# A change to a kernel

A Trainium2 kernel in raw Bass. Each change is traced through the code before it is run; then its result is given, and at the end why.

## The inputs

From the reference program:

~~~python
D_MODEL = 1024
BATCH = 1
SEQ = 512
DEPTH = 1
DEC_BATCH = 8
DEC_SEQ = 1
PAST_LEN = 4096
PAGE_SIZE = 128
D_A = D_MODEL
D_B = D_MODEL
N_MEM = 256
N_XHEADS = 4
D_XHEAD = D_MODEL // N_XHEADS
D_X = N_XHEADS * D_XHEAD
N_BRANCH = 3
K_A = 3
K_B = 31
D_FF = -(-8 * D_MODEL // (3 * 256)) * 256
SPLIT_SIZES = (D_A, D_A, D_A, D_B, D_B, D_X, N_BRANCH * D_MODEL)
D_IN = sum(SPLIT_SIZES)
EPS = 1e-6
kernel_name = "gated_branch_conv_xattn_decoder_step"
_drawn_inputs = setup_inputs
def setup_inputs(seed: int = 0) -> dict:
    key = jax.random.key(seed)
    ks = jax.random.split(key, 32)
    f32 = jnp.float32
    def nrm(k, shape, scale):
        return jax.random.normal(k, shape, f32) * scale
    def gain(k, shape):
        return 1.0 + 0.05 * jax.random.normal(k, shape, f32)
    L = DEPTH
    return {
        "x_prompt": nrm(ks[0], (BATCH, SEQ, D_MODEL), 1.0),
        "x_sample": nrm(ks[1], (DEC_BATCH, DEC_SEQ, D_MODEL), 1.0),
        "mem_prompt": nrm(ks[2], (BATCH, N_MEM, D_MODEL), 1.0),
        "cache_mem_k": nrm(ks[3], (L, DEC_BATCH, N_MEM, N_XHEADS, D_XHEAD), 1.0),
        "cache_mem_v": nrm(ks[4], (L, DEC_BATCH, N_MEM, N_XHEADS, D_XHEAD), 1.0),
        "state_conv_a": nrm(ks[5], (L, DEC_BATCH, K_A - 1, D_A), 1.0),
        "state_conv_b": nrm(ks[6], (L, DEC_BATCH, K_B - 1, D_B), 1.0),
        "norm_mix": gain(ks[7], (L, D_MODEL)),
        "w_in": nrm(ks[8], (L, D_MODEL, D_IN), D_MODEL ** -0.5),
        "b_gate": nrm(ks[9], (L, N_BRANCH * D_MODEL), 0.1),
        "conv_a_w": nrm(ks[10], (L, K_A, D_A), K_A ** -0.5),
        "w_out_a": nrm(ks[11], (L, D_A, D_MODEL), D_A ** -0.5),
        "conv_b_w": nrm(ks[12], (L, K_B, D_B), K_B ** -0.5),
        "conv_b_bias": nrm(ks[13], (L, D_B), 0.1),
        "ln_b_g": gain(ks[14], (L, D_B)),
        "ln_b_b": nrm(ks[15], (L, D_B), 0.1),
        "w_out_b": nrm(ks[16], (L, D_B, D_MODEL), D_B ** -0.5),
        "norm_mem": gain(ks[17], (L, D_MODEL)),
        "w_k": nrm(ks[18], (L, D_MODEL, N_XHEADS, D_XHEAD), D_MODEL ** -0.5),
        "w_v": nrm(ks[19], (L, D_MODEL, N_XHEADS, D_XHEAD), D_MODEL ** -0.5),
        "w_out_x": nrm(ks[20], (L, D_X, D_MODEL), D_X ** -0.5),
        "w_o": nrm(ks[21], (L, D_MODEL, D_MODEL), D_MODEL ** -0.5),
        "norm_ffn": gain(ks[22], (L, D_MODEL)),
        "w_ff_gate": nrm(ks[23], (L, D_MODEL, D_FF), D_MODEL ** -0.5),
        "w_ff_up": nrm(ks[24], (L, D_MODEL, D_FF), D_MODEL ** -0.5),
        "w_ff_down": nrm(ks[25], (L, D_FF, D_MODEL), D_FF ** -0.5),
        "norm_final": gain(ks[26], (D_MODEL,)),
    }
def setup_inputs(seed=0):
    import zlib
    import numpy as np
    out = dict(_drawn_inputs(seed))
    spreads = {}
    factors = {'ln_b_g': 3.178}
    for name, (base, spread) in spreads.items():
        noise = np.random.default_rng([zlib.crc32(name.encode()), seed]).standard_normal(out[name].shape)
        drawn = base * np.exp(spread * noise) if base else spread * noise
        out[name] = __import__('jax').numpy.asarray(drawn.astype(out[name].dtype))
    for name, factor in factors.items():
        out[name] = (out[name] * factor).astype(out[name].dtype)
    return out
~~~

## The kernel

This version passes the check below. Parts that the changes do not touch are left out, as marked.

~~~python
import itertools
from contextlib import ExitStack
import numpy as np
import concourse.bass as bass
from concourse import mybir
P = 128
D = 1024
KT = D // P
TP, TS = 512, 8
TOK = TP + TS
HALF = TOK // 2
N_MEM, NH, DH = 256, 4, 256
# ... lines 13 to 15 left out
CW = 256
HK = KT // 2
# ... lines 18 to 20 left out
SLOT = PAD + TOK
SG = 2 + TOK
MA = 16
WARM = 16
COL_AB, COL_AC, COL_AX, COL_BV, COL_BG, COL_Q, COL_GATE = (n * D for n in range(7))
BR_A, BR_B, BR_X = range(3)
(R_CB, R_MIX, R_BG, R_CA, R_CBIAS, R_LNG, R_LNB, R_FFN, R_MEM, R_ALL) = (
    0, 31, 32, 35, 38, 39, 40, 41, 42, 43)
# ... lines 29 to 35 stand in the diff
        nonlocal n
        T[name] = n
        n += count
    use("gm")
    use("mem", 2)
    for c in range(8):
        use(f"kv{c}")
        if 1 <= c <= NH:
# ... lines 44 to 50 left out
    for h in range(NH):
# ... lines 52 to 61 left out
    use("c0")
    use("pt3")
    use("c1")
# ... lines 65 to 70 stand in the diff
    use("x", 16)
    use("ba", 8)
    use("ctail")
# ... lines 74 to 86 left out
def decoder_step(nc, x_prompt, x_sample, mem_prompt, cache_mem_k, cache_mem_v, state_conv_a,
# ... lines 88 to 92 left out
    ALU, ACT, AX = mybir.AluOpType, mybir.ActivationFunctionType, mybir.AxisListType
    T = number_uses()
    def chunks(w):
        return w.rearrange("(k p) n -> p k n", p=P)
    win = chunks(w_in[0])
# ... lines 98 to 101 left out
    kcache, vcache = (c[0].rearrange("s m h e -> (s m) (h e)").rearrange("(p a) c -> p a c", a=MA)
                      for c in (cache_mem_k, cache_mem_v))
    kout, vout = (o[0, 0].rearrange("m h e -> m (h e)").rearrange("(t p) c -> p t c", p=P)
                  for o in (mem_k_out, mem_v_out))
# ... lines 106 to 113 stand in the diff
    def align(off):
        return -(-off // 32) * 32
    def at(name, shape, dt, off):
        size = 4 * int(np.prod(shape[1:]))
        used[name] = off + size
        return nc.alloc_sbuf_tensor_at(name, shape, dt, offset=base + off)
    CH_B = KT * CW * 4
    o_raw, o_wh, o_wl = 0, 2 * CH_B, 4 * CH_B
    o_bh = 6 * CH_B
    ACTV = KT * TOK
# ... lines 124 to 126 left out
    o_mg = align(o_ub + 4 * (KT + 1) * SLOT)
    o_h = o_mg + 4 * ACTV
    o_sm = o_h + 4 * ACTV
    w_raw = at("w_raw", [P, 2, KT, CW], f32, o_raw)
    w_h = at("w_h", [P, 2, KT, CW], f32r, o_wh)
    w_l = at("w_l", [P, 2, KT, CW], f32r, o_wl)
# ... lines 133 to 136 left out
    xn = [part(b, 0) for b in (big_h, big_l)]
    br = [part(b, 1) for b in (big_h, big_l)]
# ... lines 139 to 141 left out
    vM = [part(b, 2, 2 * D, D, KT * N_MEM) for b in (big_h, big_l)]
    mid = [b[:, 0:FT * TOK].rearrange("p (k t) -> p k t", t=TOK) for b in (big_h, big_l)]
    mid_f = [b[:, 0:FT * TOK] for b in (big_h, big_l)]
    o_p2h, o_p2l = o_bh + 8 * ACTV, o_bl + 8 * ACTV
    x_st = at("x_st", [P, 4, D], f32, o_bh)
    xT = at("xT", [P, KT, TOK], f32, o_bl)
    nrm_2 = at("nrm_2", [P, KT, P], f32, o_p2h)
# ... lines 149 to 154 left out
    merged = at("merged", [P, KT, TOK], f32, o_mg)
# ... lines 156 to 160 left out
    par = at("par", [P, 3, P], f32, o_h)
    kv_f = at("kv_f", [P, 2, 2, CW], f32, o_h + 4 * D)
    gm_row = at("gm_row", [KT, P], f32, o_h + 8 * D)
# ... lines 164 to 170 stand in the diff
    hg = [at(f"hg_{n}", [P, KT, TOK], f32r, o_ub + 4 * ACTV * i) for i, n in enumerate("hl")]
    y_st = at("y_st", [P, 4, D], f32, o_ub)
    ys_st = at("ys_st", [TS, D], f32, o_ub + 16 * D)
# ... lines 174 to 176 left out
    sg = at("sg", [P, 2, SG], f32, o)
    p_f = at("p_f", [P, 4, N_MEM], f32, o)
    nrm_t = at("nrm_t", [P, KT, P], f32, o)
# ... lines 180 to 186 stand in the diff
    prm = at("prm", [P, R_ALL, KT], f32, o)
    o += 4 * KT * R_ALL
    ysb = at("ysb", [P, KT, TS], f32, o)
# ... lines 190 to 194 left out
    sc = at("sc", [P, NH, MA], f32, o)
    o += 256
    pT = at("pT", [P, NH, MA], f32, o)
    o += 256
    sel = at("sel", [P, TS], f32, o)
    o += 32
    ones = at("ones", [P, 8], f32, o)
    eps = ones[:, 4:5]
    o += 32
# ... lines 204 to 210 stand in the diff
    def flat(t):
        return t[:, :, :].rearrange("p a b -> p (a b)")
    prm_f, ubyb_f, merged_f, yA_f = flat(prm), flat(ubyb), flat(merged), flat(yA)
    def param(tile, row):
        if isinstance(tile, int):
# ... lines 216 to 218 left out
    with ctx:
        acc = [ctx.enter_context(nc.psum_tensor(f"acc{n}", [P, 2, 512], f32)) for n in range(4)]
        def sem(name):
            return ctx.enter_context(nc.semaphore(name))
        acc_done = sem("acc_done")
        acc_read = sem("acc_read")
        w_loaded = [sem("w_loaded0"), sem("w_loaded1")]
        w_hi = sem("w_hi")
        hi_used = sem("hi_used")
        w_neg = sem("w_neg")
        w_sub = sem("w_sub")
        w_rest = [sem("w_rest0"), sem("w_rest1")]
# ... lines 231 to 256 left out
        at_max = sem("at_max")
        at_step = sem("at_step")
        k_loaded = [sem("k_loaded0"), sem("k_loaded1")]
# ... lines 260 to 273 stand in the diff
        u_used = sem("u_used")
        ca_step = sem("ca_step")
        v_hi = sem("v_hi")
# ... lines 277 to 312 left out
        stored = sem("stored")
        block = ctx.enter_context(nc.Block())
        def halves(use):
# ... lines 316 to 324 stand in the diff
        def two(ap):
            return ap.rearrange("p (h t) -> p h t", h=2)
        def f(ap):
            return ap.bitcast(f32)
# ... lines 329 to 339 stand in the diff
                count = src.shape[0]
                sp.dma_start(stage[n][0:count, :], src).then_inc(row_in[n], 16)
# ... lines 342 to 344 left out
            sp.dma_start(w_raw[:, 0, 0:HK, :], wk[:, 0:HK, 0:CW]).then_inc(w_first, 16)
            rows(1, mem_prompt[0, P:2 * P, :])
            sp.dma_start(w_raw[:, 0, HK:KT, :], wk[:, HK:KT, 0:CW]).then_inc(w_loaded[0], 16)
            sp.wait_ge(row_in[1], 16)
            load(1, 1, wk, CW)
            sp.wait_ge(w_loaded[0], 16)
            x_rows(0)
            x_rows(1)
            load(2, 0, wk, 2 * CW)
# ... lines 354 to 356 left out
            for c in range(3, 8):
                load(c, c % 2, wk if c < 4 else wv, (c % 4) * CW)
                if c < 5:
# ... lines 360 to 375 stand in the diff
                load(C_BA + j, j % 2, win, COL_AB + j * CW)
            for j in range(8):
                load(C_A + j, j % 2, *((woa, j // 2 * CW) if j % 2 else (win, COL_GATE + BR_A * D + j // 2 * CW)))
            for j in range(4):
                load(C_GB + j, j % 2, win, COL_GATE + BR_B * D + j * CW)
            for j in range(4):
                load(C_OB + j, j % 2, wob, j * CW)
            for j in range(4):
                load(C_WO + j, j % 2, wo, j * CW)
            sp.dma_start(conv_b_sample[0, :, 0:PAD - 1, :], state_conv_b[0, :, 1:PAD, :]).then_inc(stored, 16)
            sp.dma_start(conv_a_sample[0, :, 0:1, :], state_conv_a[0, :, 1:2, :]).then_inc(stored, 16)
            with sp.Fori(0, FT // 2) as i:
                load((i, 2, C_F), 0, wfg, i * CW)
                load((i, 2, C_F + 1), 1, wfu, i * CW)
            for p in range(4):
                for g, (k0, kn) in enumerate(((0, 8), (8, 8), (16, 6))):
                    load(C_D + 3 * p + g, (3 * p + g) % 2, wfd, p * CW, k0, kn)
            sp.wait_ge(stored, 16 * 2)
            for s in range(2):
                sp.wait_ge(kv_stored[s], 16 * 4)
            sp.wait_ge(ubo_stored, 32)
            sp.wait_ge(uao_stored, 32)
            sp.wait_ge(y_out, 16 * 5)
        @block.gpsimd
        def _(pool):
# ... lines 401 to 403 left out
            nc.gpsimd.memset(st[:, :], 1.0).then_inc(stats_clear, 1)
# ... lines 405 to 407 left out
            nc.gpsimd.memset(sel[:, :], 1.0).then_inc(sel_made, 1)
            pool.wait_ge(sel_made, 1)
            nc.gpsimd.affine_select(out=sel[:, :], in_=sel[:, :], compare_op=ALU.is_ge, fill=0.0, base=0,
                                    pattern=[[-MA, TS]], channel_multiplier=1).then_inc(sel_made, 1)
# ... lines 412 to 430 stand in the diff
                act.wait_ge(acc_done, use + 1)
            def hi_part(slot):
                for s in range(2):
                    ks = slice(s * HK, (s + 1) * HK)
                    nc.scalar.activation(w_h[:, slot, ks, :], w_raw[:, slot, ks, :], ACT.Copy).then_inc(w_hi, 1)
            def negative(slot):
                nc.scalar.activation(w_l[:, slot, :, :], w_raw[:, slot, :, :], ACT.Copy, scale=-1.0).then_inc(w_neg, 1)
            def split(c, slot, last_use=None):
                act.wait_ge(w_loaded[slot], (c // 2 + 1) * 16)
# ... lines 440 to 446 stand in the diff
                act.wait_ge(w_loaded[j % 2], i * (8 * per_body) + 16 * ((c0 + j) // 2 + 1))
                act.wait_ge(hi_used, i * per_body + (c0 + j - 1))
# ... lines 449 to 454 left out
            def parameters(w, row, count, first=0):
                src = w.rearrange("r (t p) -> (r t) p", p=P)
                a = row * KT + first
                act.dma_start(par[a % P:a % P + count, a // P, :], src[first:first + count, :]).then_inc(prow_in, 16)
# ... lines 459 to 464 left out
            def squares(n, rows):
                act.wait_ge(row_in[n], 16)
                act.wait_ge(sumsq, n)
                nc.scalar.activation(junk_norm[0:rows, :], stage[n][0:rows, :], ACT.Square,
                                     accum_out=ss[0:rows, n:n + 1]).then_inc(sumsq, 1)
            def norm_tile(use, dst, cols, rows, src=nrm_t):
                act.wait_ge(acc_read, use + 1)
                nc.scalar.activation(dst[:, :, cols], src[:, :, 0:rows], ACT.Copy).then_inc(nrm_hi, 1)
            act.wait_ge(w_first, 16)
            nc.scalar.activation(w_h[:, 0, 0:HK, :], w_raw[:, 0, 0:HK, :], ACT.Copy).then_inc(w_hi, 1)
            norm_tile(T["mem"], mn[0], slice(0, P), P)
            act.wait_ge(w_loaded[0], 16)
            nc.scalar.activation(w_h[:, 0, HK:KT, :], w_raw[:, 0, HK:KT, :], ACT.Copy).then_inc(w_hi, 1)
# ... lines 478 to 487 left out
            for c in range(8):
# ... lines 489 to 497 left out
                if c >= 4:
                    nc.scalar.activation(vM[0][:, :, (c - 4) * CW:(c - 3) * CW], kv_f[:, c % 2, :, :],
                                         ACT.Copy).then_inc(mv_hi, 1)
# ... lines 501 to 525 left out
            def probs_t(h):
                use = T[f"pt{h}"]
                done(use)
                nc.scalar.activation(pt_hl[0][:, :, :], acc[use % 4][:, :, :], ACT.Copy).then_inc(at_hi, 1)
# ... lines 530 to 536 left out
            def q_part(h, j):
# ... lines 538 to 541 left out
                nc.scalar.activation(two(q_hl[0][:, j, :]), halves(use), ACT.Copy).then_inc(q_hi, 1)
            for h in range(NH):
# ... lines 544 to 552 left out
                if h:
                    out_t(h - 1)
                    if h > 1:
                        act.wait_ge(k_used, 2 * h - 2)
                        load_k(h - 1, 1)
                    act.wait_ge(k_used, 2 * h - 1)
# ... lines 559 to 564 left out
                for t in range(4):
                    nc.scalar.activation(p_f[:, t, :], acc[use % 4][:, t // 2, (t % 2) * N_MEM:(t % 2 + 1) * N_MEM],
                                         ACT.Exp, bias=nb[:, t:t + 1], scale=DH ** -0.5,
                                         accum_out=rsum[:, t:t + 1]).then_inc(at_exp, 1)
            def load_v(h):
                for n in range(2):
                    act.dma_start(v_st[h % 2][:, n * TS:(n + 1) * TS, :],
                                  vcache[:, n * TS:(n + 1) * TS, h * DH:(h + 1) * DH]).then_inc(v_loaded[h % 2][n], 16)
            def c_copy(n, use):
# ... lines 574 to 584 stand in the diff
            act.wait_ge(k_used, 6)
# ... lines 586 to 617 stand in the diff
                    for p in range(2):
                        u0 = i * 8 + (t0 + 4 * p)
                        split_in_loop(i, 4, c0, 2 * p + 1, u0 - 1)
                        for j in range(2):
                            done(u0 + j)
                            act.wait_ge(acc_read, u0)
                            nc.scalar.activation(two(sg[:, j, 2:SG]), halves(t0 + 4 * p + j), ACT.Sigmoid,
                                                 bias=param(i * 4 + (2 * p + j), row)).then_inc(sig, 1)
                        split_in_loop(i, 4, c0, 2 * p + 2, u0 + 1)
            act.wait_ge(u_used, 1 + KT)
            gate_stage(T["x"], C_X, R_BG + BR_X, x_sig)
            for n in range(KT):
# ... lines 630 to 632 left out
                nc.scalar.activation(br[0][:, n, :], yA[:, n, :], ACT.Copy).then_inc(ba_hi, 1)
# ... lines 634 to 637 left out
            def gate_b(n, use):
# ... lines 639 to 643 left out
                nc.scalar.activation(two(sgB[:, n, :]), halves(use), ACT.Sigmoid,
                                     bias=param(n, R_BG + BR_B)).then_inc(gb_sig, 1)
# ... lines 646 to 656 left out
            def z_hi_part(k):
# ... lines 658 to 660 left out
                nc.scalar.activation(zb[0][:, k, :], ubyb[:, k, 0:TOK], ACT.Copy).then_inc(z_hi, 1)
# ... lines 662 to 673 left out
            nc.scalar.activation(two(sg[:, 1, 0:TOK]), halves(gb + 5), ACT.Sqrt, bias=eps).then_inc(ln_root, 1)
# ... lines 675 to 694 left out
            for n in range(KT):
# ... lines 696 to 700 left out
                nc.scalar.activation(hg[0][:, n, :], h_sb[:, n, :], ACT.Copy,
                                     scale=param(n, R_FFN)).then_inc(h_hi, 1)
# ... lines 703 to 741 left out
            for part_n, (a, b, read) in enumerate(y_cols):
                act.wait_ge(acc_read, read)
                for t in range(5):
                    src = y_st[:, t, a:b] if t < 4 else ys_st[:, a:b]
# ... lines 746 to 748 left out
                    nc.scalar.activation(junk[0:rows, 0:b - a], src, ACT.Square,
                                         accum_out=ssy[0:rows, 5 * part_n + t:5 * part_n + t + 1]).then_inc(y_sq, 1)
# ... lines 751 to 762 left out
        def _(dve):
            V = nc.vector
            def done(use):
                dve.wait_ge(acc_done, use + 1)
# ... lines 767 to 841 left out
            for c in range(8):
# ... lines 843 to 865 left out
                if c >= 4:
                    dve.wait_ge(mv_hi, c - 3)
                    cols = slice((c - 4) * CW, (c - 3) * CW)
# ... lines 869 to 942 left out
            def query_rows(h):
                use = T[f"qr{h}"]
                done(use)
                V.tensor_copy(qrep[:, h % 2, :], acc[use % 4][:, 0, 0:DH]).then_inc(acc_read, 1)
            def sample_scores(h, u):
# ... lines 948 to 952 left out
                ins.then_inc(k_used, 1)
            def score_max(h):
# ... lines 955 to 957 left out
                V.reduce_max(mx[:, :], scores, AX.X).then_inc(at_step, 1)
                dve.wait_ge(at_step, 2 * h + 1)
                V.tensor_scalar(nb[:, :], mx[:, :], -(DH ** -0.5), None, ALU.mult).then_inc(at_max, 1)
            def normalise(h, release):
                dve.wait_ge(at_exp, 4 * h + 4)
                V.reciprocal(rrec[:, :], rsum[:, :]).then_inc(at_step, 1)
                dve.wait_ge(at_step, 2 * h + 2)
                V.tensor_tensor(p_f[:, :, :], p_f[:, :, :],
                                rrec[:, :].rearrange("p (t m) -> p t m", m=1).broadcast_to([P, 4, N_MEM]),
                                ALU.mult).then_inc(acc_read, release)
# ... lines 968 to 994 left out
            probs_lo(3, 2)
            sample_scores(3, 0)
# ... lines 997 to 1015 stand in the diff
                    if a % TS == 0:
                        dve.wait_ge(v_loaded[h % 2][a // TS], 16 * (h // 2 + 1))
                    o_ = o_acc[:, h % 2, a % 2, :]
                    v, p = v_st[h % 2][:, a, :], pT[:, h, a:a + 1]
                    if a < 2:
                        ins = V.tensor_scalar(o_, v, p, None, ALU.mult)
                    else:
# ... lines 1023 to 1050 stand in the diff
                    y = yA[:, n, 0:TP]
                    V.tensor_scalar(y, sg[:, j, 0:TP], param(n, R_CA), None, ALU.mult).then_inc(ca_step, 1)
                    V.scalar_tensor_tensor(yA[:, n, TP:TOK], sg[:, j, SG - TS:SG], param(n, R_CA + 2),
                                           ysa[:, n, :], ALU.mult, ALU.add)
                    V.tensor_copy(ua_tail[:, n, :], sg[:, j, SG - TS - 2:SG])
                    for k in (1, 2):
# ... lines 1057 to 1067 stand in the diff
                    u0 = i * 8 + (T["x"] + 4 * p)
                    conv(i + 4, Q4[2 * p])
                    dve.wait_ge(x_sig, i * 4 + (2 * p + 2))
                    for j in range(2):
                        done(u0 + (2 + j))
                        dst = merged_f[:, bass.ds(i * (4 * TOK) + (2 * p + j) * TOK, TOK)]
                        V.tensor_tensor(two(dst), halves(T["x"] + 4 * p + 2 + j), two(sg[:, j, 2:SG]),
                                        ALU.mult).then_inc(acc_read, 1 if j else 3)
                        if j == 0:
                            conv(i + 4, Q4[2 * p + 1])
            def ba_lo_part(n):
                dve.wait_ge(ba_hi, n + 1)
                V.tensor_tensor(br[1][:, n, :], yA[:, n, :], f(br[0][:, n, :]), ALU.subtract).then_inc(ba_lo, 1)
            dve.wait_ge(u_used, 1 + KT)
            for n in range(KT):
                done(T["ba"] + n)
                V.tensor_tensor(two(yA[:, n, :]), halves(T["ba"] + n), two(yA[:, n, :]), ALU.mult) \
# ... lines 1085 to 1094 left out
            for k in range(1, KT - 1):
                V.tensor_tensor(ln_sum[:, :], ubyb[:, k, 0:TOK], ubyb[:, 0, 0:TOK] if k == 1 else ln_sum[:, :],
                                ALU.add).then_inc(ln_step, 1)
                dve.wait_ge(ln_step, k)
            for it in range(4):
# ... lines 1100 to 1102 left out
                else:
                    dve.wait_ge(cs_step, KT)
                    dve.wait_ge(cv_step, KT * K_B)
                    V.tensor_tensor(ln_sum[:, :], ubyb[:, KT - 1, 0:TOK], ln_sum[:, :], ALU.add).then_inc(ln_step, 1)
                dve.wait_ge(a_sig, 2 * it + 2)
# ... lines 1108 to 1196 left out
            def middle(i, u_gate, u_up, gate, up, release):
# ... lines 1198 to 1213 left out
                for j in range(2):
                    dve.wait_ge(f_hi, i * 2 + (j + 1))
                    cols = bass.ds(i * (2 * TOK) + j * TOK, TOK)
# ... lines 1217 to 1226 left out
            def rows_out(p):
                for j in range(2):
                    use = T[f"y{p}"] + j
                    cols = slice((2 * p + j) * P, (2 * p + j + 1) * P)
                    done(use)
                    V.tensor_copy(y_st[:, :, cols], acc[use % 4][:, 0, :].rearrange("p (t c) -> p t c", c=P))
                    V.tensor_copy(ys_st[:, cols], acc[use % 4][0:TS, 1, 0:P]).then_inc(acc_read, 1)
# ... lines 1234 to 1242 left out
            V.tensor_reduce(rfin[:, :], ssy.rearrange("p (c t) -> p t c", c=3), AX.X, ALU.add).then_inc(y_step, 1)
            dve.wait_ge(y_step, 1)
            V.tensor_scalar(ssy[:, 0:5], rfin[:, :], 1.0 / D, EPS, ALU.mult, ALU.add).then_inc(y_step, 1)
# ... lines 1246 to 1255 left out
        def _(pe):
            M = nc.tensor
            def free(use):
                if not isinstance(use, int) or use >= 4:
                    pe.wait_ge(acc_read, use - 3)
            def flip(out, src):
                rows = src.shape[0]
                return M.transpose(out, src, ident[0:rows, 0:rows])
            def flip8(use, src, rows):
                for k in range(KT):
                    last = flip(acc[use % 4][:, k // 4, (k % 4) * P:(k % 4) * P + rows], src[0:rows, k * P:(k + 1) * P])
                last.then_inc(acc_done, 1)
            def flip8_back(use, src, cols, count):
                for k in range(KT):
                    last = flip(acc[use % 4][0:count, k // 4, (k % 4) * P:(k % 4 + 1) * P], src(k)[:, cols])
                last.then_inc(acc_done, 1)
            def tile_hi(slot, j, use, x, k_at=0, ks=KT, start=True, first_half=None, ready=None):
                out = acc[use % 4]
                cols = slice(j * P, (j + 1) * P)
                for k in range(ks):
                    if ready is not None:
                        pe.wait_ge(ready[0], ready[1] + k + 1)
                    if first_half is not None and k % HK == 0:
                        pe.wait_ge(w_hi, first_half(k // HK))
                    for xs in x:
                        for b in range(2):
                            last = M.matmul(out[:, b, 0:HALF], w_h[:, slot, k, cols],
                                            xs[:, k_at + k, b * HALF:(b + 1) * HALF],
                                            start=start and k == 0 and xs is x[0], stop=False)
                return last
# ... lines 1286 to 1293 stand in the diff
                    for b in range(2):
                        last = M.matmul(out[:, b, 0:HALF], w_l[:, slot, k, cols],
                                        x[0][:, k_at + k, b * HALF:(b + 1) * HALF],
                                        start=False, stop=stop and k == ks - 1)
                return last
            def tile(slot, j, use, x, c=None):
                last = tile_hi(slot, j, use, x, first_half=c if c is None else (lambda s: 2 * c + s + 1))
# ... lines 1301 to 1307 stand in the diff
                    return c[0] * (2 * c[1]) + (2 * c[2] + s + 1)
                for j in range(2):
# ... lines 1310 to 1315 stand in the diff
            pe.wait_ge(ident_made, 2)
            for n in range(WARM):
                flip(acc[T["kv0"] % 4][:, 0, 0:P], ident[:, :])
            pe.wait_ge(gm_in, 16)
            flip(acc[T["gm"] % 4][:, 0, 0:KT], gm_row[:, :]).then_inc(acc_done, 1)
# ... lines 1321 to 1323 left out
            def prep(c):
                use = T[f"prep{c}"]
                free(use)
# ... lines 1327 to 1331 left out
            for c in range(8):
                use = T[f"kv{c}"]
                free(use)
                for m in range(2):
                    rows = slice(m * P, (m + 1) * P)
                    for n, k in itertools.product(range(2), range(KT)):
                        if c == 0 and k == 0:
                            pe.wait_ge(nrm_lo if n else nrm_hi, m + 1)
                        if m == 0 and n == 0 and k % HK == 0:
                            pe.wait_ge(w_hi, 2 * c + k // HK + 1)
                        last = M.matmul(acc[use % 4][:, m, 0:CW], mn[n][:, k, rows], w_h[:, c % 2, k, :],
                                        start=k == 0 and n == 0, stop=False)
                last.then_inc(hi_used, 1)
                for m in range(2):
                    rows = slice(m * P, (m + 1) * P)
                    for k in range(KT):
                        if m == 0 and k % HK == 0:
                            pe.wait_ge(w_sub, 2 * c + k // HK + 1)
                        last = M.matmul(acc[use % 4][:, m, 0:CW], mn[0][:, k, rows], w_l[:, c % 2, k, :],
                                        start=False, stop=k == KT - 1)
                last.then_inc(acc_done, 1)
                if 1 <= c <= NH:
                    use = T[f"kt{c - 1}"]
                    free(use)
                    pe.wait_ge(acc_read, T[f"kv{c - 1}"] + 1)
                    for e in range(2):
                        for m in range(2):
                            last = flip(acc[use % 4][:, e, m * P:(m + 1) * P],
                                        kv_f[:, (c - 1) % 2, m, e * P:(e + 1) * P])
                    last.then_inc(acc_done, 1)
                if c == 0:
                    free(T["param"])
                    pe.wait_ge(prow_in, 16 * 9)
                    for n in range(3):
                        rows = min(P, PAR - n * P)
                        last = flip(acc[T["param"] % 4][:, 0, n * P:n * P + rows], par[0:rows, n, :])
                    last.then_inc(acc_done, 1)
# ... lines 1369 to 1372 left out
            def pairs(t0, c0, xs, ready=None):
                with pe.Fori(0, 2) as i:
                    for j in range(4):
                        if j == 1 and ready is not None:
                            pe.wait_ge(*ready)
                        chunk((i, 4, c0 + j), j % 2, i * 8 + (t0 + 2 * j), t0 + 2 * j, xs[j % 2])
# ... lines 1379 to 1384 left out
            def probs_t(h):
# ... lines 1386 to 1388 left out
                for t in range(4):
                    for m in range(2):
                        last = flip(acc[use % 4][:, m, t * P:(t + 1) * P], p_f[:, t, m * P:(m + 1) * P])
                last.then_inc(acc_done, 1)
            def query_rows(h):
# ... lines 1394 to 1396 left out
                for j in range(2):
                    last = M.matmul(acc[use % 4][:, 0, j * P:(j + 1) * P],
                                    qrep[:, h % 2, j * P:(j + 1) * P], ident[:, :], start=True, stop=True)
                last.then_inc(acc_done, 1)
            def out_t(h):
# ... lines 1402 to 1406 left out
                for e in range(2):
                    for m in range(2):
                        cols = slice(h * DH + e * P, h * DH + (e + 1) * P)
                        for n, (v, p) in enumerate(((0, 0), (0, 1), (1, 0))):
                            last = M.matmul(acc[use % 4][:, e, :], vM[v][:, m, cols], pt_hl[p][:, m, :],
                                            start=m == 0 and n == 0, stop=m == 1 and n == 2)
                last.then_inc(acc_done, 1)
            for h in range(NH):
# ... lines 1415 to 1427 left out
                free(use)
                for t in range(4):
                    for e in range(2):
                        for n, (q, k) in enumerate(((0, 0), (0, 1), (1, 0))):
                            last = M.matmul(acc[use % 4][:, t // 2, (t % 2) * N_MEM:(t % 2 + 1) * N_MEM],
                                            q_hl[q][:, e, t * P:(t + 1) * P], kT[k][:, 2 * h + e, :],
                                            start=e == 0 and n == 0, stop=e == 1 and n == 2)
                last.then_inc(acc_done, 1)
            free(T["c0"])
            tile(0, 0, T["c0"], xn, c=C_CX).then_inc(acc_done, 1)
            probs_t(3)
            free(T["c1"])
            tile(0, 1, T["c1"], xn).then_inc(acc_done, 1)
            out_t(3)
            def sample_out(h):
                use = T[f"so{h}"]
                free(use)
                pe.wait_ge(v_step, MA * (h + 1))
                for e in range(2):
# ... lines 1447 to 1460 stand in the diff
            free(use)
            pe.wait_ge(u_used, 1 + KT)
            flip8_back(use, lambda k: ua_tail[:, k, :], slice(0, TS + 2), TS + 2)
            pairs(T["a"], C_A, (xn, br), (ba_lo, KT))
            def mean(use, src):
                free(use)
                for b in range(2):
                    last = M.matmul(acc[use % 4][:, b, 0:HALF], ones[:, 0:1].broadcast_to([P, P]),
                                    src[:, b * HALF:(b + 1) * HALF], start=True, stop=True)
                last.then_inc(acc_done, 1)
# ... lines 1471 to 1474 left out
            chunk(C_GB, 0, gb + 1, gb + 1, xn)
            chunk(C_GB + 1, 1, gb + 3, gb + 3, xn)
            pe.wait_ge(ln_acc, KT - 1)
            mean(gb + 5, ubyb[:, KT, :])
            chunk(C_GB + 2, 0, gb + 6, gb + 6, xn)
            chunk(C_GB + 3, 1, gb + 8, gb + 8, xn)
            for j in range(4):
                chunk(C_OB + j, j % 2, T[f"ob{j}"], T[f"ob{j}"], zb, None if j else (z_lo, 0))
                if j == 0:
                    pe.wait_ge(x_again, 16 * 5)
                for n in (2 * j, 2 * j + 1):
# ... lines 1486 to 1489 left out
                    flip(acc[use % 4][:, 1, 0:TS], xs_st[:, n * P:(n + 1) * P]).then_inc(acc_done, 1)
# ... lines 1491 to 1499 left out
            def rows_out(p):
                for j in range(2):
# ... lines 1502 to 1506 left out
                    flip(acc[use % 4][0:TS, 1, 0:P], h_sb[:, n, TP:TOK]).then_inc(acc_done, 1)
            for p in range(4):
                if p == 3:
                    rows_out(2)
                for g, (k0, kn) in enumerate(((0, 8), (8, 8), (16, 6))):
# ... lines 1512 to 1516 left out
                    for j in range(2):
# ... lines 1518 to 1520 left out
                        last = tile_hi(c % 2, j, use, mid, k0, kn, start=g == 0, first_half=None if j else halves_of)
                    last.then_inc(hi_used, 1)
                    for j in range(2):
                        last = tile_lo(c % 2, j, T[f"d{p}"] + j, mid, k0, kn, stop=g == 2,
                                       loaded=None if j else c)
# ... lines 1526 to 1554 left out
~~~

## The check

Each version is built for the chip and then run in the instruction-level simulator with its race detector on. The run must end, and the outputs must be finite and agree with the reference within bounds. A version can fail by a data race, a semaphore race, a deadlock, NaN or inf, wrong values, a read of memory that it has not written, or a refusal by the build. The simulator fills memory that was never written with NaN and refuses most reads of bytes that still belong to an earlier tile.

## Change 1, to the kernel above

~~~diff
--- before.py
+++ after.py
@@ -29,7 +29,7 @@
 PAR = R_MEM * KT
 C_KV, C_B, C_Q, C_CX, C_X, C_BA, C_A, C_GB, C_OB, C_WO, C_F, C_D, C_END = (
     0, 8, 16, 20, 28, 36, 40, 48, 52, 56, 60, 82, 94)
-C_DMA = C_B + 2
+SUB = (*range(C_B + 2), C_CX + 2, C_CX + 4)
 def number_uses():
     T, n = {}, 0
     def use(name, count=1):
@@ -65,6 +65,8 @@
     use("o3")
     for q in range(1, 8):
         use(f"cx{q}", 2)
+        if q == 1:
+            use("sm")
         if q in (3, 5, 7):
             use(f"so{(q - 3) // 2}")
     use("so3")
@@ -106,8 +108,6 @@
     xs_dram = x_sample.rearrange("s t d -> (s t) d")
     sa_dram = state_conv_a[0].rearrange("s j d -> (s j) d")
     sb_dram = state_conv_b[0].rearrange("s j d -> (s j) d")
-    sc_dram = nc.dram_tensor("sc_scratch", [NH, P, MA], f32).ap()
-    p_dram = nc.dram_tensor("p_scratch", [NH, P, MA], f32).ap()
     SB_ROWS = TS * PAD // 2
     base = -(-nc.sbuf_base // 32) * 32
     used = {}
@@ -164,7 +164,7 @@
     q_hl = [at(f"q_{n}", [P, 2, TOK], f32r, o_h + 8 * TOK * i) for i, n in enumerate("hl")]
     pt_hl = [at(f"pt_{n}", [P, 2, TP], f32r, o_h + 16 * TOK + 8 * TP * i) for i, n in enumerate("hl")]
     k_st = at("k_st", [P, MA, DH], f32, o_mg)
-    v_st = [at("v_st0", [P, MA, DH], f32, o_mg), at("v_st1", [P, MA, DH], f32, o_p2h)]
+    v_st = [at("v_st0", [P, MA, DH], f32, o_p2h), at("v_st1", [P, MA, DH], f32, o_mg)]
     o_acc = at("o_acc", [P, 2, 2, DH], f32, o_p2l)
     ln_sum = at("ln_sum", [P, TOK], f32, o_p2l)
     uao = at("uao", [TS + 2, D], f32, o_p2h)
@@ -180,7 +180,10 @@
     ubo = at("ubo", [PAD + TS, D], f32, o)
     o = align(o + 8 * SG)
     qrep = at("qrep", [P, 2, DH], f32, o)
-    p32 = at("p32", [NH * TS, N_MEM], f32, o)
+    m_rep = at("m_rep", [NH, P], f32, o)
+    m_max = at("m_max", [NH, TS], f32, o + 4 * P)
+    rden = at("rden", [P, TS], f32, o + 4 * (P + TS))
+    o_s = at("o_s", [P, 2, 2 * TS], f32, o + 4 * (P + 2 * TS))
     o += 8 * DH
     ident = at("ident", [P, P], f32, o)
     o += 4 * P
@@ -204,7 +207,7 @@
     st = at("st", [P, 64], f32, o)
     o += 256
     ss, rs_, mx, nb, rsum, rrec = (st[:, a:b] for a, b in ((0, 8), (8, 16), (16, 20), (20, 24), (24, 28), (28, 32)))
-    mx32, nb32, rsum32, rrec32 = (st[0:NH * TS, 32 + n:33 + n] for n in range(4))
+    p_max, nb_s, rsum_s = (st[:, a:a + NH] for a in (0, 4, 8))
     ssy, rfin, t_ = st[:, 36:51], st[:, 51:56], st[:, 56:64]
     assert base + o <= nc.sbuf_usable_end, (base + o, nc.sbuf_usable_end)
     junk_norm = at("junk_norm", [P, D], f32, o_bh + 4 * (ACTV + KT * N_MEM))
@@ -260,14 +263,11 @@
         v_loaded = [[sem(f"v_loaded{h}{n}") for n in range(2)] for h in range(2)]
         k_used = sem("k_used")
         sel_made = sem("sel_made")
-        sc_out = sem("sc_out")
-        sc_rows = sem("sc_rows")
-        p_out = sem("p_out")
-        p_cols = sem("p_cols")
+        sm_step = sem("sm_step")
+        sm_flip = sem("sm_flip")
+        sm_exp = sem("sm_exp")
+        so_lo = sem("so_lo")
         v_step = sem("v_step")
-        ss_max = sem("ss_max")
-        ss_exp = sem("ss_exp")
-        ss_step = sem("ss_step")
         cv_step = sem("cv_step")
         cs_step = sem("cs_step")
         c_copied = sem("c_copied")
@@ -316,9 +316,11 @@
             return acc[use % 4][:, :, 0:HALF]
         def turn(c):
             if isinstance(c, int):
-                return (c - C_DMA) // 2 + 1
+                return sum(n not in SUB for n in range(c % 2, c + 1, 2))
             i, per_pass, offset = c
-            return i * (per_pass // 2) + ((offset - C_DMA) // 2 + 1)
+            return i * (per_pass // 2) + turn(offset)
+        def subtracted(c):
+            return 2 * SUB.index(c) + 2
         def ob(n):
             return T[f"ob{n // 2}"] + n % 2
         z_tmp = [ubyb[:, KT, 0:TOK], sg[:, 0, 0:TOK]]
@@ -329,11 +331,12 @@
         @block.sync
         def _(sp):
             def load(c, slot, src, col, k0=0, kn=KT):
-                if isinstance(c, int) and c < C_DMA + 2:
-                    if c >= 2:
-                        sp.wait_ge(w_sub, 2 * c - 2)
-                else:
+                if not isinstance(c, int):
                     sp.wait_ge(w_rest[slot], turn(c) * 16 - 16)
+                elif c - 2 in SUB:
+                    sp.wait_ge(w_sub, subtracted(c - 2))
+                elif c >= 2:
+                    sp.wait_ge(w_rest[slot], turn(c - 2) * 16)
                 sp.dma_start(w_raw[:, slot, 0:kn, :], src[:, k0:k0 + kn, bass.ds(col, CW)]) \
                     .then_inc(w_loaded[slot], 16)
             def rows(n, src):
@@ -360,16 +363,12 @@
                     rows(c + 4, sb_dram[(c - 3) * SB_ROWS:(c - 2) * SB_ROWS, :])
                 elif c == 5:
                     rows(9, sa_dram)
-            def pairs(c0, bodies, sources):
-                with sp.Fori(0, bodies) as i:
-                    for j in range(4):
-                        src, col = sources[j % 2]
-                        load((i, 4, c0 + j), j % 2, src, i * (2 * CW) + (col + (j // 2) * CW))
             for j in range(8):
                 load(C_B + j, j % 2, win, (COL_BV if j % 2 else COL_BG) + j // 2 * CW)
             for j in range(4):
                 load(C_Q + j, j % 2, win, COL_Q + j * CW)
-            pairs(C_CX, 2, ((win, COL_AC), (win, COL_AX)))
+            for j in range(8):
+                load(C_CX + j, j % 2, win, (COL_AX if j % 2 else COL_AC) + j // 2 * CW)
             for j in range(8):
                 load(C_X + j, j % 2, *((wox, j // 2 * CW) if j % 2 else (win, COL_GATE + BR_X * D + j // 2 * CW)))
             for j in range(4):
@@ -412,19 +411,22 @@
             pool.wait_ge(sel_made, 2)
             nc.gpsimd.affine_select(out=sel[:, :], in_=sel[:, :], compare_op=ALU.is_ge, fill=0.0, base=MA - 1,
                                     pattern=[[MA, TS]], channel_multiplier=-1).then_inc(sel_made, 1)
-            for c in range(C_DMA):
-                if c >= 2:
-                    pool.wait_ge(acc_done, T[f"kv{c - 2}"] + 1)
-                for s in range(2):
-                    ks = slice(s * HK, (s + 1) * HK)
-                    pool.wait_ge(w_hi, 2 * c + s + 1)
-                    nc.gpsimd.tensor_tensor(w_l[:, c % 2, ks, :], w_raw[:, c % 2, ks, :], f(w_h[:, c % 2, ks, :]),
-                                            ALU.subtract).then_inc(w_sub, 1)
-            for c in range(C_DMA, C_END):
-                pool.wait_ge(w_neg, c - C_DMA + 1)
-                pool.dma_start(w_l[:, c % 2, :, :].rearrange("p k n -> p (k n)"),
-                               w_raw[:, c % 2, :, :].rearrange("p k n -> p (k n)"),
-                               accum_op=ALU.add).then_inc(w_rest[c % 2], 16)
+            for c in range(C_END):
+                if c in SUB:
+                    if 2 <= c < C_B + 2:
+                        pool.wait_ge(acc_done, T[f"kv{c - 2}"] + 1)
+                    elif c >= C_B + 2:
+                        pool.wait_ge(acc_done, T["c1" if c == C_CX + 2 else f"cx{c - C_CX - 2}"] + (1 if c == C_CX + 2 else 2))
+                    for s in range(2):
+                        ks = slice(s * HK, (s + 1) * HK)
+                        pool.wait_ge(w_hi, 2 * c + s + 1)
+                        nc.gpsimd.tensor_tensor(w_l[:, c % 2, ks, :], w_raw[:, c % 2, ks, :], f(w_h[:, c % 2, ks, :]),
+                                                ALU.subtract).then_inc(w_sub, 1)
+                else:
+                    pool.wait_ge(w_neg, sum(n not in SUB for n in range(c + 1)))
+                    pool.dma_start(w_l[:, c % 2, :, :].rearrange("p k n -> p (k n)"),
+                                   w_raw[:, c % 2, :, :].rearrange("p k n -> p (k n)"),
+                                   accum_op=ALU.add).then_inc(w_rest[c % 2], 16)
         @block.scalar
         def _(act):
             def done(use):
@@ -440,7 +442,7 @@
                 if c >= 2:
                     act.wait_ge(hi_used, c - 1)
                 hi_part(slot)
-                if c >= C_DMA:
+                if c not in SUB:
                     done(last_use)
                     negative(slot)
             def split_in_loop(i, per_body, c0, j, last_use):
@@ -574,11 +576,14 @@
                 done(use)
                 nc.scalar.activation(two(sg[:, n, 2:SG]), halves(use), ACT.Copy).then_inc(c_copied, 1)
             def sample_out(h):
-                use = T[f"so{h}"]
-                done(use)
+                act.wait_ge(acc_read, T[f"so{h}"] + 1)
                 nc.scalar.activation(br[0][:, 2 * h:2 * h + 2, TP:TOK],
-                                     acc[use % 4][:, 0, 0:2 * TS].rearrange("p (e s) -> p e s", e=2),
-                                     ACT.Copy).then_inc(v_hi, 1)
+                                     o_s[:, h % 2, :].rearrange("p (e s) -> p e s", e=2), ACT.Copy).then_inc(v_hi, 1)
+            def sample_exp():
+                act.wait_ge(acc_read, T["sm"] + 1)
+                for h in range(NH):
+                    nc.scalar.activation(pT[:, h, :], sc[:, h, :], ACT.Exp, bias=nb_s[:, h:h + 1], scale=DH ** -0.5,
+                                         accum_out=rsum_s[:, h:h + 1]).then_inc(sm_exp, 1)
             split(C_CX + 1, 1, T["q31"])
             probs_t(3)
             c_copy(0, T["c0"])
@@ -586,32 +591,24 @@
             load_k(3, 1)
             c_copy(1, T["c1"])
             out_t(3)
+            load_v(0)
             split(C_CX + 2, 0, T["c1"])
             act.wait_ge(k_used, 8)
-            act.dma_start(sc_dram.rearrange("h p a -> p h a"), sc[:, :, :]).then_inc(sc_out, 16)
-            act.wait_ge(sc_out, 16)
-            act.dma_start(p32[:, :], sc_dram.rearrange("h (s q) a -> (h s) (q a)", q=MA)).then_inc(sc_rows, 16)
-            load_v(0)
-            act.wait_ge(ss_max, 1)
-            nc.scalar.activation(p32[:, :], p32[:, :], ACT.Exp, bias=nb32, scale=DH ** -0.5,
-                                 accum_out=rsum32).then_inc(ss_exp, 1)
-            act.wait_ge(ss_step, 3)
-            act.dma_start(p_dram.rearrange("h (s q) a -> (h s) (q a)", q=MA), p32[:, :]).then_inc(p_out, 16)
-            act.wait_ge(p_out, 16)
-            act.dma_start(pT[:, :, :], p_dram.rearrange("h p a -> p h a")).then_inc(p_cols, 16)
             load_v(1)
             for q in range(2, 8):
                 split(C_CX + q + 1, (q + 1) % 2, T[f"cx{q - 1}"] + 1)
+                if q == 2:
+                    sample_exp()
+                if q in (4, 5):
+                    act.wait_ge(v_step, MA * (q - 3))
+                    load_v(q - 2)
                 if q % 2 == 0:
-                    if q >= 4:
-                        sample_out(q // 2 - 2)
+                    if q == 6:
+                        sample_out(0)
                     act.wait_ge(u_used, q + 1)
                     for n in range(2):
                         c_copy(n, T[f"cx{q}"] + n)
-                if q in (4, 5):
-                    act.wait_ge(v_step, MA * (q - 3))
-                    load_v(q - 2)
-            for h in (2, 3):
+            for h in (1, 2, 3):
                 sample_out(h)
             def gate_stage(t0, c0, row, sig):
                 with act.Fori(0, 2) as i:
@@ -997,19 +994,25 @@
             dve.wait_ge(c_copied, 2)
             out_lo(3, 2)
             sample_scores(3, 1)
+            dve.wait_ge(k_used, 8)
+            V.reduce_max(p_max, sc[:, :, :], AX.X).then_inc(sm_step, 1)
             V.memset(sg[:, :, 0:2], 0.0).then_inc(u_used, 1)
             conv(2, range(taps[NH], CV - 1))
-            dve.wait_ge(sc_rows, 16)
-            V.reduce_max(mx32, p32[:, :], AX.X).then_inc(ss_step, 1)
-            dve.wait_ge(ss_step, 1)
-            V.tensor_scalar(nb32, mx32, -(DH ** -0.5), None, ALU.mult).then_inc(ss_max, 1)
             conv(2, [K_B])
-            dve.wait_ge(ss_exp, 1)
-            V.reciprocal(rrec32, rsum32).then_inc(ss_step, 1)
-            dve.wait_ge(ss_step, 2)
-            V.tensor_scalar(p32[:, :], p32[:, :], rrec32, None, ALU.mult).then_inc(ss_step, 1)
+            def group_max():
+                dve.wait_ge(sm_flip, 1)
+                V.reduce_max(m_max[:, :], acc[T["sm"] % 4][0:NH, 0, 0:P].rearrange("h (s q) -> h s q", q=MA),
+                             AX.X).then_inc(sm_step, 1)
+                dve.wait_ge(sm_step, 2)
+                V.tensor_copy(m_rep[:, :].rearrange("h (s q) -> h s q", q=MA),
+                              m_max[:, :].rearrange("h (s q) -> h s q", q=1).broadcast_to([NH, TS, MA])) \
+                    .then_inc(sm_step, 1)
+            def group_bias():
+                done(T["sm"])
+                V.tensor_scalar(nb_s, acc[T["sm"] % 4][:, 1, 0:NH], -(DH ** -0.5), None, ALU.mult) \
+                    .then_inc(acc_read, 1)
             def sample_sum(h):
-                dve.wait_ge(p_cols, 16)
+                dve.wait_ge(sm_exp, NH)
                 if h >= 2:
                     done(T[f"so{h - 2}"])
                 for a in range(MA):
@@ -1023,28 +1026,40 @@
                         dve.wait_ge(v_step, MA * h + a - 1)
                         ins = V.scalar_tensor_tensor(o_, v, p, o_, ALU.mult, ALU.add)
                     ins.then_inc(v_step, 1)
-            def sample_lo(h):
+            def sample_norm(h):
                 use = T[f"so{h}"]
                 done(use)
+                if h >= 2:
+                    dve.wait_ge(so_lo, h - 1)
+                V.reciprocal(rden[:, :], acc[use % 4][:, 0, 2 * TS:3 * TS]).then_inc(sm_step, 1)
+                dve.wait_ge(sm_step, 4 + h)
+                V.tensor_tensor(o_s[:, h % 2, :].rearrange("p (e s) -> p e s", e=2),
+                                acc[use % 4][:, 0, 0:2 * TS].rearrange("p (e s) -> p e s", e=2),
+                                rden[:, :].rearrange("p (e s) -> p e s", e=1).broadcast_to([P, 2, TS]),
+                                ALU.mult).then_inc(acc_read, 1)
+            def sample_lo(h):
                 dve.wait_ge(v_hi, h + 1)
                 cols = slice(TP, TOK)
-                V.tensor_tensor(br[1][:, 2 * h:2 * h + 2, cols],
-                                acc[use % 4][:, 0, 0:2 * TS].rearrange("p (e s) -> p e s", e=2),
-                                f(br[0][:, 2 * h:2 * h + 2, cols]), ALU.subtract).then_inc(acc_read, 1)
+                V.tensor_tensor(br[1][:, 2 * h:2 * h + 2, cols], o_s[:, h % 2, :].rearrange("p (e s) -> p e s", e=2),
+                                f(br[0][:, 2 * h:2 * h + 2, cols]), ALU.subtract).then_inc(so_lo, 1)
             C3 = ((range(0, 5), range(5, 11)), ((), range(11, 13)), (range(13, 15), range(15, 20)), (range(20, 24), ()))
             for it in range(4):
                 if it >= 2:
-                    sample_lo(it - 2)
+                    sample_norm(it - 2)
                 if it:
                     dve.wait_ge(c_copied, 2 * it + 2)
                     V.memset(mx[:, 1:2], 0.0).then_inc(acc_read, 2)
-                    sample_sum((0, 2, 3)[it - 1])
+                    sample_sum(it)
+                if it == 3:
+                    sample_lo(0)
                 conv(3, C3[it][0])
                 for j in range(2):
                     use = T[f"cx{2 * it + 1}"] + j
                     done(use)
                     V.tensor_tensor(two(sg[:, j, 2:SG]), halves(use), two(sg[:, j, 2:SG]),
                                     ALU.mult).then_inc(acc_read, 1)
+                if it == 0:
+                    group_max()
                 for j in range(2):
                     n, use = 2 * it + j, T[f"cx{2 * it + 1}"] + j
                     dve.wait_ge(acc_read, use + 1)
@@ -1057,11 +1072,16 @@
                         dve.wait_ge(ca_step, 2 * n + k)
                         V.scalar_tensor_tensor(y, sg[:, j, k:k + TP], param(n, R_CA + k), y, ALU.mult, ALU.add) \
                             .then_inc(ca_step if k == 1 else u_used, 1)
+                    if it == 0 and j == 0:
+                        group_bias()
                 conv(3, C3[it][1])
-                if it == 1:
-                    sample_sum(1)
-            for h in (2, 3):
-                sample_lo(h)
+                if it == 0:
+                    sample_sum(0)
+            sample_norm(2)
+            sample_lo(1)
+            sample_norm(3)
+            sample_lo(2)
+            sample_lo(3)
             conv(3, range(24, CV))
             with dve.Fori(0, 2) as i:
                 for p in range(2):
@@ -1286,8 +1306,8 @@
             def tile_lo(slot, j, use, x, k_at=0, ks=KT, stop=True, loaded=None):
                 out = acc[use % 4]
                 cols = slice(j * P, (j + 1) * P)
-                if isinstance(loaded, int) and loaded < C_DMA:
-                    pe.wait_ge(w_sub, 2 * loaded + 2)
+                if isinstance(loaded, int) and loaded in SUB:
+                    pe.wait_ge(w_sub, subtracted(loaded))
                 elif loaded is not None:
                     pe.wait_ge(w_rest[slot], turn(loaded) * 16)
                 for k in range(ks):
@@ -1301,7 +1321,7 @@
                 if j:
                     last.then_inc(hi_used, 1)
                 return tile_lo(slot, j, use, x, loaded=c)
-            def chunk(c, slot, use, static, x, ready=None):
+            def chunk(c, slot, use, static, x, ready=None, between=None):
                 def halves_of(s):
                     if isinstance(c, int):
                         return c * 2 + (s + 1)
@@ -1310,6 +1330,8 @@
                     free(use + j)
                     last = tile_hi(slot, j, static + j, x, ready=None if j else ready,
                             first_half=None if j else halves_of)
+                    if between is not None and j == 0:
+                        between()
                 last.then_inc(hi_used, 1)
                 for j in range(2):
                     tile_lo(slot, j, static + j, x, loaded=None if j else c).then_inc(acc_done, 1)
@@ -1447,14 +1469,26 @@
                     for n in range(2):
                         last = M.matmul(acc[use % 4][:, 0, e * TS:(e + 1) * TS], o_acc[:, h % 2, n, e * P:(e + 1) * P],
                                         sel[:, :], start=n == 0, stop=n == 1)
+                pe.wait_ge(sm_exp, NH)
+                last = M.matmul(acc[use % 4][:, 0, 2 * TS:3 * TS], rsum_s[:, h:h + 1].broadcast_to([P, P]), sel[:, :],
+                                start=True, stop=True)
                 last.then_inc(acc_done, 1)
+            def max_rows():
+                free(T["sm"])
+                pe.wait_ge(sm_step, 1)
+                flip(acc[T["sm"] % 4][0:NH, 0, 0:P], p_max).then_inc(sm_flip, 1)
+            def max_columns():
+                pe.wait_ge(sm_step, 3)
+                flip(acc[T["sm"] % 4][:, 1, 0:NH], m_rep[:, :]).then_inc(acc_done, 1)
             pe.wait_ge(sel_made, 3)
             for q in range(1, 8):
-                chunk(C_CX + q, q % 2, T[f"cx{q}"], T[f"cx{q}"], xn)
+                chunk(C_CX + q, q % 2, T[f"cx{q}"], T[f"cx{q}"], xn, between=max_columns if q == 2 else None)
+                if q == 1:
+                    max_rows()
                 if q >= 3 and q % 2:
                     sample_out((q - 3) // 2)
             sample_out(3)
-            pairs(T["x"], C_X, (xn, br), (acc_read, T["x"]))
+            pairs(T["x"], C_X, (xn, br), (so_lo, NH))
             for j in range(4):
                 chunk(C_BA + j, j % 2, T["ba"] + 2 * j, T["ba"] + 2 * j, xn)
             use = T["ctail"]
~~~

### Trace

1. The diff's hunks, in order.
- `C_DMA` becomes `SUB` = chunks 0..9, 22, 24.
- PSUM use "sm" is added after cx1.
- The two DRAM scratches go.
- `v_st[0]` moves to `o_p2h`, `v_st[1]` to `o_mg`.
- `m_rep`, `m_max`, `rden`, `o_s` replace `p32` over `qrep`.
- `p_max`, `nb_s`, `rsum_s` take st columns 0..11.
- Semaphores: `sm_step`, `sm_flip`, `sm_exp`, `so_lo` in; seven out.
- `turn`, `subtracted`, `load`, the C_CX loads and the Pool loop are recounted.
- ACT: `sample_out`, `sample_exp`, order of `load_v`.
- DVE: group max, bias, norm, lo, order of sums.
- PE: `tile_lo`, `chunk(between)`, denominator matmul, two flips, `pairs` ready.

2. Does `turn` still match `w_rest`? Slot 0 DMA chunks are 10,12,14,16,18,20,26,28..., so turn(20)=6, turn(26)=7, turn(28)=8. Slot 1 is 11,13,..., turn(21)=6, turn(23)=7. `load(12)` waits turn(10)=1, 16. `load(22)` waits w_rest[0] at 96, chunk 20. `load(24)` has 22 in SUB, index 10: w_sub 22. `load(26)` waits w_sub 24. `load(10)` waits w_sub 18, chunk 8's second half. The loop load (i,2,60) waits (i+turn(60)-1)*16, the preceding slot-0 chunk. Every count agrees.

3. Is `w_l` overwritten early by the new subtracts? Chunk 22's slot 0 was last read by chunk 20, uses c0 and c1; Pool waits `T["c1"]+1`. Chunk 24 waits `T["cx2"]+2`, the last use of chunk 22. Chunk 26 goes back to ACT's `done(last_use)` with cx4+1. `w_neg` for chunk 23 is 24-11=13; ACT made 10..21 (12), then 23. `if c not in SUB` skips the negatives of 22 and 24. PE reads after `subtracted(loaded)`. `w_raw` is also read by `hi_part`, but Pool waited `w_hi` first, so the reload is ordered after both.

4. Uses and releases. Order of uses: c0, pt3, c1, o3, cx1(2), sm, cx2(2), cx3(2), so0, cx4.. DVE releases: cx1 twice, `group_bias` +1, memset +2 for cx2, cx3 twice, `sample_norm(0)` +1, cx4, cx5, norm(1), cx6, cx7, norm(2), norm(3). The order is identical. PE's acc_done order: cx1, then sm inside cx2 before its `tile_lo`. The same. Later uses shift by one modulo 4, and the visible code indexes through T; the loop "x" takes 8 per trip, so its static banks hold.

5. Does the max chain lock up? PE `max_rows` needs acc_read sm-3 (c1's predecessors and c1, released by `out_lo(3,2)`) and sm_step 1. DVE's `reduce_max(p_max...)` follows `wait_ge(k_used, 8)`. `group_max` waits sm_flip, makes sm_step 2, waits 2, makes 3. `max_columns` sits after cx2's first high tile, which needs w_hi of chunk 22; ACT runs `split(C_CX + 2...)` before the loop. `group_bias` waits done(sm). ACT's `sample_exp` comes after split(23), whose needs are chunk 21 and cx1. Its acc_read of sm+1 is given by the bias write. u_used 3 then needs only the j loop. No cycle is found.

6. Shapes and PSUM. `p_max` [128,4] flips to 4 partitions by 128 in bank 0 of sm; `m_rep` [4,128] flips to [128,4] in bank 1. DVE has read bank 0 before sm_step 3, so PE never shares a bank with it. acc[cx2] is a different pair of banks, so the transposes do not clear bits of the open group there; the Trainium skill's PSUM page limits that clearing to the bank written. In `sample_out` the denominator's start=True clears bits of finished groups only; data stays. The `tensor_tensor` of norm has one PSUM input, `rden` being SBUF.

7. Values. Cache rows are (s m) -> p a with 16 per row, so p = 16s + m//16. The group max over q=16 covers one sample; `m_rep` repeats it; the exp is unnormalised, `accum_out` sums a, and matmul of `rsum_s` broadcast with `sel` gives the sample's denominator on every partition. Dividing after the V sum is equal mathematically.

8. New aliases. `m_rep` 512 + 32 + 32 + 128 = 704 bytes, below 2048. `qrep`'s last PE read precedes sample_scores(3), whose own reads of `qrep` on DVE `k_used` 8 covers. St columns 0..11 belonged to `ss` and `rs_`, whose printed uses are input norms that precede xn; `mx[:, 1:2]` is column 17, outside.

9. `v_st[0]` on `o_p2h`: 16384 bytes cover the region of kT high and vM high. Is vM still being read? `load_v(0)` follows ACT's `out_t(3)`; its body is left out, but it reads the product of PE's out_t(3), so that product has to be complete. `v_st[1]` shares `k_st`: `act.wait_ge(k_used, 8)` stands before `load_v(1)`. `merged` on `o_mg` is first written by DVE after sample_sum(3) and after sample_norm(3), whose `done(use)` waits for PE's sample_out(3), which itself waits for v_step 64.

10. V reloads. q=4 waits v_step 16 (sum 0, end of it=0), load_v(2) into slot 0; q=5 waits 32, load_v(3). DVE sums 0,1,2,3 keep `MA * h` in order. The reload at q=4 precedes the u_used 5 wait, so sum(2) in it=2 finds its data. For h=2, `done(so0)` protects `o_acc`.

11. Tail and `o_s`. sm_step: 3, then the reciprocals 4..7, matched by `4 + h`. norm(2) rewrites o_s[0] after so_lo 1; sample_lo(0) ran in it=3, after ACT's v_hi 1 at q=6, so ACT's read is past. norm(3) waits so_lo 2, after sample_lo(1). ACT's sample_out(1) comes after split(28), which needs cx6+1 only. sample_lo(0) in it=3 waits for ACT at q=6, which needs u_used 7 from it=2 only after sample_out(0). PE's sample_out(3) needs v_step 64 and cx6 released. All advance.

12. `pairs(... (so_lo, NH))`: so_lo 4 means all sample columns of br low; the highs come before through v_hi. The prompt columns were written earlier by DVE and ACT.

13. Weighing. No fault found in the printed lines. The riskiest new access is Pool's subtract into `w_l` for chunks 22 and 24, closed by the acc_done waits on c1 and cx2; next is `v_st[0]` over vM, closed by ACT's out_t(3). The forecast is a pass; residual doubt lies in left-out lines.

Verdict before the run: it passes the check (chance of passing: 83 in 100).

### Result

The version passed the check. It also gave the right result on a Trainium2 chip.

## Why change 1 passed

A near version failed with a data race:

~~~text
RaceCondition: Single-core race (core 0)
WRITE(w_raw_49) without proper synchronization with prior op WRITE(w_raw_49) that updates w_loaded0 to 176, but this WRITE only waited on w_loaded0 >= 160. Both are SDMA packets (numbered per (queue, engine) ring, over the whole run, in the order their producers registered them): prior is packets on HWDGE queue of SP (qSPDynamicHW) engines 0,1,2,3,4,5,6,7,8,9,10,11,12,13,14,15 (#31 on engine 0); current is packets on HWDGE queue of SP (qSPDynamicHW) engines 0,1,2,3,4,5,6,7,8,9,10,11,12,13,14,15 (#33 on engine 0): same ring (engine 0), but no packet from #31 up to (not including) #33 carries DM [cut]
[cut]
~~~

From that version to this one:

~~~diff
--- before.py
+++ after.py
@@ -332,8 +332,10 @@
         def _(sp):
             def load(c, slot, src, col, k0=0, kn=KT):
-                if isinstance(c, int) and c - 2 in SUB:
+                if not isinstance(c, int):
+                    sp.wait_ge(w_rest[slot], turn(c) * 16 - 16)
+                elif c - 2 in SUB:
                     sp.wait_ge(w_sub, subtracted(c - 2))
-                elif not isinstance(c, int) or c >= 2:
-                    sp.wait_ge(w_rest[slot], turn(c) * 16 - 16)
+                elif c >= 2:
+                    sp.wait_ge(w_rest[slot], turn(c - 2) * 16)
                 sp.dma_start(w_raw[:, slot, 0:kn, :], src[:, k0:k0 + kn, bass.ds(col, CW)]) \
                     .then_inc(w_loaded[slot], 16)
~~~

The change lets `SUB` contain chunks 22 and 24, so `turn(c)` no longer rises by one at every load of a slot. The place easiest to break is the reload of `w_raw` in `load`.

For chunk 22 the earlier tenant of slot 0 is chunk 20, done by accumulating DMA. `turn(20)` counts 10, 12, 14, 16, 18, 20, giving 6, and `sp.wait_ge(w_rest[slot], turn(c - 2) * 16)` waits for 96. That increment follows the accumulate, which follows `w_neg`, which follows `w_loaded[0]`.

The near version used `turn(c) * 16 - 16`. Chunk 22 is in `SUB`, so `turn(22)` is also 6 and the wait is 80, chunk 18 only. `w_loaded[0]` reaches (c // 2 + 1) * 16: 160 for chunk 18, 176 for chunk 20. The message has exactly these: a write that waited on `w_loaded0 >= 160` against a prior write that brings it to 176, so the pair is the loads of 22 and 20. Both ran on SP's queue, which does not order their writes; the message says so, and the Trainium skill's DMA page states that two DMAs on one engine are not ordered. The deciding count comes from the code.

The trace in hindsight. Step 2 decided it: "`load(22)` waits w_rest[0] at 96, chunk 20" is the count the near version lacked, though step 13 ranks Pool's subtract as riskier.

One slip, harmless: step 11 says split(28) "needs cx6+1 only"; `split` also waits `w_loaded[0]` at (28 // 2 + 1) * 16 = 240, and that load waits `w_rest[0]` at 7 * 16 = 112.

Step 9 rests on the left-out `out_t` body and on the left-out lines that define `part`, which places vM, and kT; step 8 on partly printed uses of `ss` and `rs_`. The pass settles these for the simulator, and the chip run gave the right result.

To carry over. When some chunks leave a counted DMA path, recompute each reload's wait from the buffer's previous tenant, especially for the first chunk that left; its own count minus one names an older tenant.
